# A change to a kernel

A Trainium2 kernel in raw Bass. Each change is traced through the code before it is run; then its result is given, and at the end why.

## The inputs

From the reference program:

~~~python
D_MODEL = 1024
BATCH = 1
SEQ = 256
DEPTH = 1
CHUNK = 64
Q_BLOCK = 128
TOKEN_BLOCK = 128
EPS = 1e-6
SB_HEADS = 8
SB_HEAD_DIM = 64
SB_WIDTH = SB_HEADS * SB_HEAD_DIM
MLA_HEADS = 8
MLA_NOPE_DIM = 64
MLA_ROPE_DIM = 32
MLA_QK_DIM = MLA_NOPE_DIM + MLA_ROPE_DIM
MLA_V_DIM = 64
MLA_Q_RANK = 384
MLA_KV_RANK = 256
MLA_WIDTH = MLA_HEADS * MLA_V_DIM
ROPE_THETA = 10000.0
MIX_WIDTH = SB_WIDTH + MLA_WIDTH
IN_SPLITS = (SB_WIDTH, 2 * SB_WIDTH, 3 * SB_WIDTH,
             3 * SB_WIDTH + MLA_Q_RANK,
             3 * SB_WIDTH + MLA_Q_RANK + MLA_KV_RANK)
IN_PROJ_WIDTH = 3 * SB_WIDTH + MLA_Q_RANK + MLA_KV_RANK + MLA_ROPE_DIM
PEER_HEADS = 8
PEER_N_KEYS = 128
PEER_N_EXPERTS = PEER_N_KEYS * PEER_N_KEYS
PEER_KEY_DIM = 256
PEER_HALF_DIM = PEER_KEY_DIM // 2
PEER_TOPK = 16
DEPTH_2 = 2
GRID_W = 64
CTX_LEN = 256
FOURIER_WIDTH = D_MODEL // 4
FOURIER_GROUPS = 4
FOURIER_GROUP_DIM = FOURIER_WIDTH // FOURIER_GROUPS
DIFF_WIDTH = D_MODEL - FOURIER_WIDTH
def setup_inputs(seed=0):
    out = dict(first_inputs(seed))
    for name, value in second_inputs(seed + 1).items():
        if name != "x":
            out[name + "_2"] = value
    return out
def setup_inputs(seed=0):
    import zlib
    import numpy as np
    out = dict(_drawn_inputs(seed))
    spreads = {}
    factors = {'cq_norm': 5.559,
     'ckv_norm': 3.715,
     'q_norm': 4.879,
     'k_norm': 4.94,
     'sb_out_norm': 4.996,
     'mla_out_norm': 5.003,
     'ffn_norm': 8.0,
     'peer_w_q': 4.932,
     'peer_sub_keys': 4.917,
     'peer_u': 5.431,
     'peer_v': 4.919,
     'mix_norm_g_2': 2.792,
     'ev_lambda_q2_2': 8.0,
     'ev_lambda_k2_2': 8.0,
     'ev_subln_g_2': 25.98,
     'od_pw1_b_2': 43.292,
     'od_dw_b_2': 34.499,
     'od_ln_g_2': 91.336,
     'od_ln_b_2': 200.0,
     'od_pw2_b_2': 156.907,
     'ada_b_2': 3.474,
     'ffn_norm_g_2': 8.0,
     'ev_lambda_q1_2': 6.025,
     'ev_lambda_k1_2': 3.77}
    for name, (base, spread) in spreads.items():
        noise = np.random.default_rng([zlib.crc32(name.encode()), seed]).standard_normal(out[name].shape)
        drawn = base * np.exp(spread * noise) if base else spread * noise
        out[name] = __import__('jax').numpy.asarray(drawn.astype(out[name].dtype))
    for name, factor in factors.items():
        out[name] = (out[name] * factor).astype(out[name].dtype)
    return out
~~~

## The kernel

This version passes the check below. Parts that the changes do not touch are left out, as marked.

~~~python
from contextlib import ExitStack
import numpy as np
import concourse.bass as bass
from concourse import mybir
ALU = mybir.AluOpType
ACT = mybir.ActivationFunctionType
F32 = mybir.dt.float32
F32R = mybir.dt.float32r
I32 = mybir.dt.int32
U32 = mybir.dt.uint32
AX = mybir.AxisListType
P = 128
T = 256
TB = T // P
D = 1024
KC = D // P
# ... lines 17 to 22 left out
J = 128
UT = J // 2
H2, VD = 6, 128
S2 = 2 * T
FF = 2816
NF = FF // P
# ... lines 29 to 36 left out
SLOT = 1024
NB = 4
LAMBDA_INIT = 0.2
FF_PEEL, FF_UNROLL, FF_LOOPS = 3, 4, 4
# ... lines 41 to 53 left out
    for layer in range(2):
# ... lines 55 to 83 left out
def plan_groups():
# ... lines 85 to 100 left out
    g += [("norm", 4)] + [("wo", c) for c in range(4)]
    g += [("norm", 5)] + [("pq", c) for c in range(8)]
    g += [("ss", tb, q) for tb in range(TB) for q in range(4)]
    g += [("u", c) for c in range(UT // 2)]
    g += [("rt", 0), ("rt", 1)]
    g += [("u", c) for c in range(UT // 2, UT)]
# ... lines 107 to 114 stand in the diff
    g += [("rt2", p) for p in range(3)] + [("eo", c) for c in range(4)]
    g.append(("norm", 8))
    g += [(x, 0, f) for f in range(NF) for x in ("fa", "fb")]
    g.append(("norm", 9))
# ... lines 119 to 124 left out
TILES = plan_tiles()
GROUPS = plan_groups()
TILE_NO = {name: n for n, name in enumerate(TILES)}
# ... lines 128 to 139 left out
def split_no(n):
    return sum(t[0] in BY_POOL + BY_DVE for t in TILES[:n])
def pool_no(n):
    return sum(by_pool(t) for t in TILES[:n])
def dve_no(n):
    return split_no(n) - pool_no(n)
def at(it, per, value, n):
    v = value(n)
    return v if it is None else it * (value(n + per) - v) + v
# ... lines 149 to 154 stand in the diff
LAST_TILE["f", 0] = TILE_NO["ef", 1]
for _l in range(2):
    for _f in range(NF):
        LAST_TILE["fa", _l, _f] = TILE_NO["a", _l, _f]
        LAST_TILE["fb", _l, _f] = TILE_NO["b", _l, _f]
# ... lines 160 to 175 left out
def build(nc, d):
    with ExitStack() as ctx:
        def sb(name, shape, dt=F32):
            return ctx.enter_context(nc.sbuf_tensor(name, shape, dt))
        def sem(name):
            return ctx.enter_context(nc.semaphore(name))
# ... lines 182 to 184 left out
        wh = sb("wh", [P, 2, SLOT], F32R)
        wl = sb("wl", [P, 2, SLOT], F32R)
# ... lines 187 to 192 left out
        fgh, fgl = (nc.alloc_sbuf_tensor_at(name, [P, 2, T], F32R, offset=arena_at + 4 * (J * T - n * 2 * T))
# ... lines 194 to 210 left out
        acc_all = ctx.enter_context(nc.psum_tensor("acc_all", [P, 2048], F32))
        acc = [acc_all[:, 512 * i:512 * (i + 1)] for i in range(4)]
# ... lines 213 to 242 left out
        mixed = a1["mixed"].rearrange("p (c t) -> p c t", t=T)
# ... lines 244 to 275 left out
        hch, hcl = (nc.alloc_sbuf_tensor_at(name, [P, KC, T], F32R, offset=arena_at + 4 * a3_at[place][0])
# ... lines 277 to 279 left out
        hc = a3["hc"].rearrange("p (c t) -> p c t", t=T)
        kall = a3["kall"].rearrange("p (h s) -> p h s", h=H2)
# ... lines 282 to 293 left out
        mix2 = a3["mix2"].rearrange("p (c t) -> p c t", t=T)
# ... lines 295 to 305 left out
        tile_ready = [sem(f"tile_ready{i}") for i in range(NS)]
        high_ready = sem("high_ready")
        low_by_pool, low_by_dve = sem("low_by_pool"), sem("low_by_dve")
        tile_used = sem("tile_used")
# ... lines 310 to 315 stand in the diff
        bank_full = [sem(f"bank_full{i}") for i in range(NB)]
        bank_drained = [sem(f"bank_drained{i}") for i in range(NB)]
        x_loaded = [sem(f"x_loaded{q}") for q in range(4)]
        ones_made, gain_loaded = sem("ones_made"), sem("gain_loaded")
# ... lines 320 to 326 left out
        normed = sem("normed")
# ... lines 328 to 353 left out
        x_added = sem("x_added")
# ... lines 355 to 375 left out
        def used(eng, n, it=None, per=0):
            eng.wait_ge(tile_used, at(it, per, split_no, n + 1))
        def split_high(n, it=None, per=0):
            eng, q = nc.scalar, split_no(n)
            s, u = use(n, NS)
            eng.wait_ge(tile_ready[s], at(it, per, lambda m: 16 * (m // NS + 1), n))
            if q >= 2:
                eng.wait_ge(tile_used, at(it, per, split_no, n) - 1)
            nc.scalar.activation(wh[:, q % 2, :], ring[:, s, :], ACT.Copy).then_inc(high_ready, 1)
        def split_low(eng, n, it=None, per=0):
            q = split_no(n)
            eng.wait_ge(high_ready, at(it, per, split_no, n) + 1)
            if q >= 2:
                eng.wait_ge(tile_used, at(it, per, split_no, n) - 1)
# ... lines 390 to 392 left out
        def low_ready(eng, n, it=None, per=0):
            if by_pool(TILES[n]):
                eng.wait_ge(low_by_pool, at(it, per, pool_no, n) + 1)
            else:
                eng.wait_ge(low_by_dve, at(it, per, dve_no, n) + 1)
        def is_split(n):
            return n < len(TILES) and TILES[n][0] in BY_POOL + BY_DVE
        def full(eng, name):
            b = GROUP_NO[name] % NB
            if name in LAST_TILE:
                used(eng, LAST_TILE[name])
            else:
                eng.wait_ge(bank_full[b], bank_fills(name))
            return psr[b]
        def drains(ins, name):
            return ins.then_inc(bank_drained[GROUP_NO[name] % NB], 1)
# ... lines 409 to 434 left out
        def _(sp):
            src = {"in": d["w_in"], "wo": d["w_o"], "pq": d["w_q"],
                   "sk": d["sub_keys"], "u": d["peer_u"], "v": d["peer_v"],
                   "ek": d["ev_k"], "ev": d["ev_v"], "eq": d["ev_q"], "ef": d["ev_f"], "eo": d["ev_o"],
                   "pw1": d["pw1"], "pw2": d["pw2"]}
            def released(n, it=None, per=0):
                kind, c = TILES[n][0:2]
                if is_split(n):
# ... lines 443 to 448 stand in the diff
                name = TILES[n]
                if n >= NS:
                    released(n - NS, it, per)
                if name[0] in ("a", "b", "d"):
# ... lines 453 to 457 left out
                sp.dma_start(ring[:, n % NS, 0:a.shape[1]], a).then_inc(tile_ready[n % NS], 16)
            for q in range(4):
                sp.dma_start(x[:, 2 * q:2 * q + 2, :], d["x"][:, 2 * q:2 * q + 2, :]).then_inc(x_loaded[q], 16)
            sp.dma_start(prm[:, 0:KC], d["params"][:, 0:KC]).then_inc(gain_loaded, 16)
            load(0)
            load(1)
            sp.dma_start(prm[:, KC:], d["params"][:, KC:]).then_inc(small_loaded, 16)
            load(2)
            sp.dma_start(cst[:, :], d["consts"]).then_inc(small_loaded, 16)
            load(3)
            sp.dma_start(pos_i[:, :], d["positions"]).then_inc(small_loaded, 16)
            def load_ada(m, it=None):
                if m >= 2:
                    sp.wait_ge(ada_used, m - 1 if it is None else it * 2 + (m - 1))
                a = d["ada_w"][m] if it is None else d["ada_w"][it * 2 + m]
                sp.dma_start(ada_w[:, m % 2, :], a).then_inc(ada_in[m % 2], 16)
# ... lines 474 to 479 left out
            while n < len(TILES):
                kind = TILES[n][0]
                if n == 2 * NS:
                    for k in range(3):
                        sp.dma_start(wuq[:, k, :], d["w_uq"][k]).then_inc(latent_weights, 16)
                    for k in range(2):
                        sp.dma_start(wukv[:, k, :], d["w_ukv"][k]).then_inc(latent_weights, 16)
# ... lines 487 to 513 left out
            for q in range(4):
                sp.wait_ge(final, q + 1)
                sp.dma_start(d["out"][:, 2 * q:2 * q + 2, :], h[:, 2 * q:2 * q + 2, :]).then_inc(out_stored, 16)
            sp.wait_ge(out_stored, 64)
        @block.tensor
        def _(pe):
            mm = nc.tensor.matmul
            g_at = [0]
            def bank(name):
                assert GROUPS[g_at[0]] == name, (GROUPS[g_at[0]], name)
                b, u = use(g_at[0], NB)
                g_at[0] += 1
                if u:
                    pe.wait_ge(bank_drained[b], u)
                return psr[b]
            def fills(ins, name):
                ins.then_inc(bank_full[GROUP_NO[name] % NB], 1)
            def tile(*name):
                s, u = use(TILE_NO[name], NS)
                pe.wait_ge(tile_ready[s], 16 * (u + 1))
                return ring[:, s, :]
# ... lines 535 to 542 left out
            def raw_product(n, out, width, start=True, sums=None, turn=0):
# ... lines 544 to 546 left out
                pe.wait_ge(high_ready, split_no(n) + 1)
                for k in range(KC):
                    if sums is not None and k % 2 == 0:
                        pe.wait_ge(squares, squares_before(sums) + k // 2 + 1)
                        for c in (k, k + 1):
                            last = mm(ps[:, 0:T], ones, sq[:, c * T:(c + 1) * T], start=(c == 0), stop=(c == KC - 1),
                                      skip_group_check=True)
                        if k == KC - 2:
                            fills(last, ("norm", sums))
                        pe.wait_ge(raw_low, 4 * turn + k // 2 + 1)
# ... lines 557 to 561 left out
                for k in range(KC):
                    last = mm(out[:, 0:cols], wl[:, b, k * P:(k + 1) * P], raw_h[:, k, 0:cols], start=False, stop=True,
                              skip_group_check=True)
                last.then_inc(tile_used, 1)
            def w8(t):
                return t.rearrange("p (k n) -> p k n", k=KC)
            def features(ps, kind, c, src, chunks=(0, 1), ready=None):
                for m in chunks:
                    w = w8(tile(kind, 2 * c + m))
                    for k in range(KC):
                        if ready is not None and m == 0 and k % 2 == 0:
                            pe.wait_ge(ready, k // 2 + 1)
# ... lines 574 to 580 stand in the diff
                    return mm(out, w, a, start=start, stop=stop, skip_group_check=True)
                pe.wait_ge(high_ready, at(it, per, split_no, n) + 1)
                for q, (out, cols, hi, lo) in enumerate(products):
                    if turn is not None and q % 2 == 0 and q < KC:
                        pe.wait_ge(h_low, 4 * turn + q // 2 + 1)
                    one(out, wh[:, b, cols], hi, start=(q in starts))
                    if not low_first:
                        one(out, wh[:, b, cols], lo)
                low_ready(pe, n, it, per)
                for out, cols, hi, lo in products:
# ... lines 591 to 597 stand in the diff
                return hch[:, k, :], hcl[:, k, :]
            def split_features(kind, c, groups, turn=None, chunks=(0, 1)):
                banks = [(bank(name), parts) for name, parts in groups]
                for m in chunks:
                    split_product(TILE_NO[kind, 2 * c + m],
                                  [(ps[:, m * T:(m + 1) * T], chunk(k), *parts(k)) for ps, parts in banks for k in range(KC)],
                                  range(0, KC * len(banks), KC) if m == 0 else (), turn=turn if m == 0 else None)
                return banks[0][0]
            def split_tokens(tiles, width, blocks):
                at_k, starts = 0, range(0)
                for n in tiles:
                    per = SLOT // width
# ... lines 610 to 619 left out
            def h_parts(k):
# ... lines 621 to 662 left out
            pe.wait_ge(normed, 1)
            latent("uq", wuq, cqn, 3, 384)
            project_in(1)
            pe.wait_ge(normed, 2)
# ... lines 667 to 689 left out
            for i, new, one, two_, three, four in attention_rounds():
# ... lines 691 to 715 left out
                if three is not None:
# ... lines 717 to 722 left out
                    outputs(acc[1], lambda tb: sbv[:, tb, 64 * three:64 * three + 64], two["pa"][:, three % 2, :], three)\
                        .then_inc(o_done, 1)
                if four is not None:
                    if four % 2 == 0 and four:
                        pe.wait_ge(mo_moved, four // 2)
                    drained(pe, ("pT", four))
# ... lines 729 to 738 stand in the diff
                    if c == m == 0:
                        raw_product(n, psr[GROUP_NO["pq", 0] % NB][:, 0:T], T, sums=5, turn=0)
                        bank(("pq", 0))
                    else:
                        ps = bank(("pq", c)) if m == 0 else psr[GROUP_NO["pq", c] % NB]
# ... lines 744 to 789 left out
            def expert_out(it=None, first=False):
                for j in range(KC):
# ... lines 792 to 794 left out
                    pe.wait_ge(high_ready, at(it, KC, split_no, n) + 1)
                    def products(act_part, weights, start=False, stop=False):
                        for tb in range(TB):
                            for half in range(2):
                                last = mm(sums[2 * tb + half][:, :], act_part[:, j, tb * P:(tb + 1) * P],
                                          weights[:, w, half * 512:(half + 1) * 512], start=start, stop=stop,
                                          skip_group_check=True)
# ... lines 802 to 805 left out
                    products(hh, wl, stop=True).then_inc(tile_used, 1)
# ... lines 807 to 809 left out
            for q in range(4):
# ... lines 811 to 817 left out
                                                   vtok[:, 2 * tb + c // 4, c % 4 * P:(c % 4 + 1) * P], ident)
                fills(last, ("vt", q))
            for m in range(4):
                raw_product(TILE_NO["eq", m], acc[m], T + 2, sums=6 if m == 0 else None, turn=1)
# ... lines 822 to 827 stand in the diff
                ps = bank(("fy", tb))
                for n, m in enumerate(("dc", "ds")):
                    for c in range(2):
# ... lines 831 to 836 stand in the diff
            for c in range(2):
                for n, m in enumerate(("ct", "nst")):
                    for tb in range(TB):
# ... lines 840 to 845 stand in the diff
            for g in range(4):
                r, c = 64 * (g % 2), g // 2
# ... lines 848 to 855 stand in the diff
                         [(ps[:, tb * T:(tb + 1) * T], what, parts, tb) for what, parts, ps in banks for tb in range(TB)])
            split_tokens([TILE_NO["ev", 2 + m] for m in range(4)], 512,
                         [(acc[2 * s + tb][:, :], (s, tb), parts, tb) for s, parts in enumerate((hc_parts, h_parts))
                          for tb in range(TB)])
            pe.wait_ge(rotated, 2)
            for what, i in diff_order():
# ... lines 862 to 884 left out
                else:
                    pe.wait_ge(o2_moved, i + 1)
                    for tb in range(TB):
                        n = 2 * (2 * i + tb)
                        last = mm(acc[3][:, n:n + 2], osq[:, i, tb * P:(tb + 1) * P], ones[:, 0:2], start=True, stop=True,
                                  skip_group_check=True)
# ... lines 891 to 897 left out
            drained(pe, ("fw", 0))
# ... lines 899 to 901 left out
            def ffn(layer):
                per = 3 * FF_UNROLL
                def up(what, f, it, turn=None):
# ... lines 905 to 907 left out
                    if f < 2 and it is None:
                        raw_product(n, psr[b], T + 2, sums=(8, 11)[layer] if (what, f) == ("a", 0) else None, turn=(2, 4)[layer])
                        return
                    split_product(n, [(psr[b][:, 0:T], chunk(k), *h_parts(k)) for k in range(KC)], (0,), it=it, per=per, turn=turn)
                def down(f, it):
                    q = NF * layer + f
                    pe.wait_ge(fg_low, q + 1 if it is None else it * FF_UNROLL + (q + 1))
# ... lines 915 to 927 stand in the diff
            def replicas(c):
                n = PE_CONV.index(c)
                drained(pe, ("pw1", c))
                if n == 0:
# ... lines 932 to 939 left out
            def packed_conv(c):
# ... lines 941 to 943 left out
                for k in range(TAPG):
                    for b in range(4):
                        last = mm(ps[32 * b:32 * b + 32, 0:T], diag[:, n, k, 32 * b:32 * b + 32],
                                  rep[:, n % 2, b, 4 * k:4 * k + T], start=(k == 0), stop=(k == TAPG - 1),
                                  skip_group_check=True)
# ... lines 949 to 978 left out
        def _(act):
# ... lines 980 to 1022 left out
            def silu_and_lambda():
# ... lines 1024 to 1026 left out
                drains(A(small[:, 2:4], ps[:, 0:2], ACT.Exp), ("lam",))
            def h_highs(turn, shift=None, pieces=range(4)):
                for q in pieces:
                    act.wait_ge(h_made, 4 * turn + q + 1)
# ... lines 1031 to 1039 left out
            def highs_after(*names):
                for name in names:
                    if is_split(TILE_NO[name] + 2):
                        split_high(TILE_NO[name] + 2)
            def latent_ready(what):
                for hf in range(2):
                    for tb in range(TB):
# ... lines 1047 to 1054 left out
                        drains(ins, (what, tb, hf))
# ... lines 1056 to 1059 left out
            for c in IN_ORDER:
# ... lines 1061 to 1082 left out
                drains(ins, ("in", c))
# ... lines 1084 to 1100 left out
            for i, new, one, two_, three, four in attention_rounds():
                if two_ is not None:
# ... lines 1103 to 1115 left out
                    drains(ins, ("s", two_))
                if three is not None:
# ... lines 1118 to 1120 left out
                    drains(A(two["PT"][:, three % 2, :], ps[:, 0:ATT], ACT.Copy), ("pT", three))
# ... lines 1122 to 1130 left out
                if new is not None:
                    ps = full(act, ("qkT", new))
                    drains(A(qkT[0:QKD, new, :], ps[0:QKD, :], ACT.Copy), ("qkT", new))
                if three is not None and three % 2:
                    act.wait_ge(o_done, three + 1)
                    A(sbT[:, three // 2, :], acc[1][:, 0:T], ACT.Copy).then_inc(o_moved, 1)
# ... lines 1137 to 1139 left out
                if four is not None and four % 2:
                    act.wait_ge(mo_done, four + 1)
                    A(mlaT[:, four // 2, :], acc[3][:, 0:T], ACT.Copy).then_inc(mo_moved, 1)
# ... lines 1143 to 1146 left out
            norm(5, x[:, :, :], KC, [], prev=("norm", 4), piece_ready=lambda q: drained(act, ("wo", q)),
# ... lines 1148 to 1156 left out
            for c in range(2, 8):
                highs_after(("pq", 2 * c), ("pq", 2 * c + 1))
                ps = full(act, ("pq", c))
                drains(A(qT[:, 2 * c:2 * c + 2, :], ps[:, :], ACT.Copy), ("pq", c))
            split_high(TILE_NO["u", 0])
            split_high(TILE_NO["u", 1])
            for tb in range(TB):
                for q in range(4):
                    ps = full(act, ("ss", tb, q))
                    drains(A(sc[:, tb, 4 * q:4 * q + 4, :], ps[:, :].rearrange("p (m n) -> p m n", n=NKEY), ACT.Copy),
# ... lines 1167 to 1185 left out
            for n in range(2):
                ps = full(act, ("rt", n))
                A(rT[:, 3, n * P:(n + 1) * P], ps[:, 2 * P:3 * P], ACT.Copy, scale=-1.0)
                drains(A(rT[:, 0:3, n * P:(n + 1) * P], ps[:, 0:3 * P].rearrange("p (q t) -> p q t", q=3), ACT.Copy),
# ... lines 1190 to 1231 left out
            for half in range(2):
                drains(A(vtok[:, half, :], full(act, ("vs", half))[:, :], ACT.Copy), ("vs", half))
# ... lines 1234 to 1244 left out
            for c in range(1, 3):
                if c == 2:
                    highs_after(("eq", 2 * c), ("eq", 2 * c + 1))
                    ps = full(act, ("q", c))
                    drains(A(qf[:, 2 * c:2 * c + 2, :], ps[:, :].rearrange("p (h t) -> p h t", h=2), ACT.Copy), ("q", c))
                if c == 1:
                    norm(7, ctxT[:, :, :], KC, [(late_loaded, 32), (h_low, 12)], prev=("norm", 6))
            highs_after(("ef", 0), ("ef", 1))
            ps = full(act, ("f", 0))
            drains(A(fT[:, :, :], ps[:, :].rearrange("p (h t) -> p h t", h=2), ACT.Copy), ("f", 0))
            rootof(7)
            for tb in range(TB):
                ps = full(act, ("fy", tb))
# ... lines 1258 to 1271 stand in the diff
            for what, s in (("v2", 2), ("vc", 0)):
                ps = full(act, (what, "B"))
                drains(A(vall[:, s:s + 2, 512:768], ps[:, :].rearrange("p (b n) -> p b n", b=2), ACT.Copy), (what, "B"))
            highs_after(("ev", 2), ("ev", 3))
            used(act, TILE_NO["ev", 5])
            for s in range(4):
                A(vall[:, s, 0:512], acc[s][:, :], ACT.Copy).then_inc(values_in, 1)
            for what, i in diff_order():
                if what == "s2":
                    b = i % 2
                    act.wait_ge(neg_max2, i + 1)
                    for c in range(2):
# ... lines 1284 to 1287 left out
                        drains(A(E01[c][i % 3], ps[:, :], ACT.Exp, scale=SBD ** -0.5,
# ... lines 1289 to 1291 left out
                elif what == "aT":
# ... lines 1293 to 1295 left out
                    A(aT[i // 2 % 2][:, :, (i % 2) * P:(i % 2 + 1) * P],
                      acc[i % 2][:, :].rearrange("p (s t) -> p s t", s=4), ACT.Copy).then_inc(aT_moved, 1)
                elif what == "o2":
                    act.wait_ge(o2_made, i + 1)
                    A(osq[:, i, :], acc[2][:, 0:T], ACT.Square)
                    A(oT[:, i, :], acc[2][:, 0:T], ACT.Copy).then_inc(o2_moved, 1)
            act.wait_ge(o_means, 1)
            A(small[:, 20:32], small[:, 8:20], ACT.Sqrt).then_inc(o_root, 1)
            def ffn(layer):
                per = 3 * FF_UNROLL
# ... lines 1306 to 1309 left out
                def step(f, it=None):
                    b = GROUP_NO["fa", layer, f] % NB
                    raw = f < 2 and it is None
                    if raw:
                        turn, shift = (3, 5)[layer], mod(layer, 3)
# ... lines 1315 to 1324 left out
                        act.wait_ge(gated, NF * layer + f + 1)
                        A(fgh[:, f, :], fg[:, f, :], ACT.Copy).then_inc(fg_high, 1)
# ... lines 1327 to 1341 left out
                    A(fgh[:, f % 2, :], fg[:, f % 2, :], ACT.Copy).then_inc(fg_high, 1)
# ... lines 1343 to 1373 left out
            def replicas(c):
# ... lines 1375 to 1377 left out
                for b in range(4):
                    act.wait_ge(rep_made, 4 * n + b + 1)
                    A(rep[:, n % 2, b, :], acc[b][:, 0:REPW], ACT.Copy).then_inc(rep_moved, 1)
            for what, c in conv_order():
# ... lines 1382 to 1385 left out
                elif what == "conv":
                    ps = full(act, ("conv", c))
                    drains(A(cv[:, c, :], ps[:, 0:T], ACT.Identity, bias=par("dw_b")[:, c:c + 1]), ("conv", c))
            norm(10, xc[:, :, :], KC, [], prev=("norm", 9), piece_ready=lambda q: act.wait_ge(centred, q + 1))
            rootof(10)
            for q in range(4):
                if q < 3:
                    act.wait_ge(ln_made, q + 1)
                else:
                    act.wait_ge(normed, 6)
# ... lines 1396 to 1403 left out
        def _(dve):
# ... lines 1405 to 1407 left out
            def norm(k, n=D, out=None):
# ... lines 1409 to 1415 left out
                drains(TS(ms[:, :], ps[:, 0:T], 1.0 / n, EPS, ALU.mult, ALU.add), ("norm", k))
# ... lines 1417 to 1423 left out
            def normalise(turn, gain, shift=None, between={}, inverse=None, k=None):
                def piece(q):
# ... lines 1426 to 1429 left out
                    for c in (2 * q, 2 * q + 1):
                        ins = STT(out=h[:, c, :], in0=x[:, c, :], scalar=gain[:, c:c + 1], in1=source,
                                  op0=ALU.mult, op1=ALU.mult)
                        if c == 7 and k is not None:
                            drains(ins, ("norm", k))
# ... lines 1435 to 1437 left out
                def low(q):
                    dve.wait_ge(h_high, 4 * turn + q + 1)
# ... lines 1440 to 1467 left out
            def raw_lows(turn, gain, q):
                dve.wait_ge(raw_high, 4 * turn + q + 1)
# ... lines 1470 to 1557 left out
            for i, new, one, two_, three, four in attention_rounds():
# ... lines 1559 to 1569 left out
                if one is not None:
                    ps = full(dve, ("t", one))
                    drained(dve, ("z", one))
                    drains(TT(two["la"][:, one % 2, :], ps[:, 0:ATT], two["dd"][:, one % 2, :], ALU.add), ("t", one))
                if new is not None:
# ... lines 1575 to 1581 left out
                    drains(TT(two["dd"][:, b, :], ps[:, 0:ATT], sp_, ALU.subtract), ("z", new))
# ... lines 1583 to 1593 left out
            for c in range(4):
                ps = full(dve, ("wo", c))
                xs = x[:, 2 * c:2 * c + 2, :]
                drains(TT(xs, ps[:, :].rearrange("p (c t) -> p c t", c=2), xs, ALU.add), ("wo", c))
                drained(dve, ("wo", c))
# ... lines 1599 to 1606 left out
            for c in range(2):
                ps = full(dve, ("pq", c))
                drains(TT(qT[:, 2 * c:2 * c + 2, :], ps[:, :].rearrange("p (c t) -> p c t", c=2),
# ... lines 1610 to 1630 left out
            for tb in range(TB):
# ... lines 1632 to 1642 left out
                TT(r_b[:, :, :], r_b[:, :, :], small[:, 40:48].unsqueeze(2).broadcast_to([P, PH, TOPK]),
                   ALU.subtract).then_inc(router_max, 1)
# ... lines 1645 to 1714 left out
            def c_lows(j, it=None):
# ... lines 1716 to 1718 left out
                TT(hl[:, j % KC, :], part, hh[:, j % KC, :], ALU.subtract).then_inc(c_low, 1)
# ... lines 1720 to 1734 left out
            for half in range(2):
                drains(V.tensor_copy(vtok[:, 2 + half, :], full(dve, ("vs", 2 + half))[:, :]), ("vs", 2 + half))
            shift_low(1, mod(0, 0))
            for q in range(4):
                ps = full(dve, ("vt", q))
                xs = x[:, 2 * q:2 * q + 2, :]
                drains(TT(xs, ps[:, :].rearrange("p (c t) -> p c t", c=2), xs, ALU.add), ("vt", q))
# ... lines 1742 to 1758 left out
            for n in range(2):
                for c in range(3):
                    if n or c == 2:
                        drained(dve, ("qk"[n], c))
                src = (qf, kall[:, :, T:S2])[n]
# ... lines 1764 to 1769 stand in the diff
                ins = TT(src, src, rot[:, :, :], ALU.add)
                ins.then_inc(rotated, 1)
                dve.wait_ge(rotated, n + 1)
# ... lines 1773 to 1792 left out
            TS(small[:, 8:20], acc[3][:, 0:4 * H2:2], 1.0 / VD, EPS, ALU.mult, ALU.add).then_inc(o_means, 1)
# ... lines 1794 to 1799 left out
            for p_ in range(3):
                piece = slice(p_ * 512, (p_ + 1) * 512)
                ps = full(dve, ("rt2", p_))
                drains(STT(out=a3["mix2"][:, piece], in0=a3["oT"][:, piece], scalar=subln, in1=ps[:, :],
                           op0=ALU.mult, op1=ALU.mult), ("rt2", p_))
            shift_low(2, mod(0, 3))
            for c in range(4):
# ... lines 1807 to 1811 left out
                drains(ins, ("eo", c))
# ... lines 1813 to 1818 left out
            def ffn(layer):
                per = 3 * FF_UNROLL
                def rescale_a(f):
# ... lines 1822 to 1824 left out
                    drains(TT(fs[:, f, :], psr[b][:, 0:T], rinv[:, :], ALU.mult), ("fa", layer, f))
                def step(f, it=None):
# ... lines 1827 to 1831 left out
                    if f < 2 and it is None:
                        def rescale_b():
                            used(dve, TILE_NO["b", layer, f])
                            raw_shift(small[:, 10 + f:11 + f], psr[bb])
                            drains(TT(fg[:, f, :], psr[bb][:, 0:T], rinv[:, :], ALU.mult), ("fb", layer, f))
# ... lines 1837 to 1841 left out
                        def gated_low():
                            dve.wait_ge(fg_high, q)
                            TT(fgl[:, f, :], fg[:, f, :], fgh[:, f, :], ALU.subtract).then_inc(fg_low, 1)
# ... lines 1845 to 1862 left out
                    nc.vector.nop().then_inc(gated, 1)
                    dve.wait_ge(fg_high, q if it is None else it * FF_UNROLL + q)
                    TT(fgl[:, f % 2, :], fg[:, f % 2, :], fgh[:, f % 2, :], ALU.subtract).then_inc(fg_low, 1)
                over_ff(dve, step)
# ... lines 1867 to 1874 stand in the diff
                    if layer == 0 and f % 2 and f >= 3:
                        dve.wait_ge(x_added, f - 1)
                        raw_lows(3, gsc[:, 3, :], f // 2 - 1)
            norm(8)
# ... lines 1879 to 1888 left out
            def gate(c):
                if c < 2:
# ... lines 1891 to 1894 left out
                    TT(csig[:, c, :], acc[2 * c + 1][:, 0:T], rinv[:, :], ALU.mult).then_inc(rescaled, 1)
# ... lines 1896 to 1903 left out
                drains(STT(out=upad[:, c, PADL:PADL + T], in0=ps[:, 0:T], scalar=pb[:, 2 * c:2 * c + 1],
                           in1=csig[:, c % 2, :], op0=ALU.add, op1=ALU.mult), ("pw1", c))
            chunks = range(PE_CONV[0])
            def convolve(k0, k1):
                n = len(chunks)
                with dve.Fori(k0, k1) as k:
                    for i, c in enumerate(chunks):
                        dve.wait_ge(dve_step, k * n + (st.n + i - k0 * n - n + 1))
# ... lines 1912 to 1932 left out
            drains(TS(ms[:, :], ps[:, 0:T], 1.0 / D, None, ALU.mult), ("mean", 0))
# ... lines 1934 to 1945 left out
            for q in range(4):
# ... lines 1947 to 1951 left out
                ins.then_inc(ln_made if q < 3 else normed, 1)
            shift_low(4, mod(1, 3))
            for c in range(4):
# ... lines 1955 to 1959 left out
                drains(ins, ("pw2", c))
# ... lines 1961 to 1976 left out
        def _(pool):
# ... lines 1978 to 1998 left out
                                                  ALU.is_equal, ALU.mult)
                ins.then_inc(rows_by_pool, 1)
            peer_added(pool)
# ... lines 2002 to 2009 stand in the diff
            pieces = [(i, k) for i in range(len(PE_CONV)) for k in range(2)]
            half = TAPG * 4 // 2
            def diagonal(n):
                for _ in range(min(n, len(pieces))):
# ... lines 2014 to 2057 left out
def _by_tiles(w):
    k, n = w.shape
    return np.ascontiguousarray(w.reshape(k // P, P, n // P, P).transpose(2, 1, 0, 3)).reshape(n // P, P, -1)
# ... lines 2061 to 2068 left out
def kernel(**inputs):
# ... lines 2070 to 2072 left out
    w_in = np.zeros((D, 2304), np.float32)
    w_in[:, 0:2208] = a["w_in"][0]
    w_tiles = _by_tiles(w_in)
# ... lines 2076 to 2083 left out
    fw = a["ev_fourier_w_2"][0].reshape(2, 2, 64, 64).transpose(1, 2, 0, 3).reshape(P, P)
    dw = np.zeros((4 * TAPG, KC, P), np.float32)
    dw[:CONV] = a["od_dw_w_2"][0].reshape(CONV, KC, P)
    params = {
# ... lines 2088 to 2099 left out
        "k_norm": np.broadcast_to(a["k_norm"], (P, QKD)), "fw": fw,
    }
    c1, c2 = constants()
    arrays = {
        "x": _feature_major(a["x"]), "ctx": _feature_major(a["ctx_2"]).reshape(P, -1),
# ... lines 2105 to 2111 stand in the diff
            a["peer_sub_keys"][0].transpose(3, 1, 0, 2).reshape(P, 2, 1024).transpose(1, 0, 2)),
        "peer_u": np.ascontiguousarray(
            a["peer_u"][0].reshape(P, J, KC, P).transpose(1, 3, 2, 0)).reshape(J, P, -1),
        "peer_v": np.ascontiguousarray(a["peer_v"][0].reshape(P, J, D).transpose(1, 0, 2)),
        "ada_w": np.ascontiguousarray(
# ... lines 2117 to 2130 left out
~~~

## The check

Each version is built for the chip and then run in the instruction-level simulator with its race detector on. The run must end, and the outputs must be finite and agree with the reference within bounds. A version can fail by a data race, a semaphore race, a deadlock, NaN or inf, wrong values, a read of memory that it has not written, or a refusal by the build. The simulator fills memory that was never written with NaN and refuses most reads of bytes that still belong to an earlier tile.

## Change 1, to the kernel above

~~~diff
--- before.py
+++ after.py
@@ -107,8 +107,8 @@
     g += [("g", c) for c in range(T // GB)]
     g += [("vs", q) for q in range(4)] + [("vt", q) for q in range(4)]
     g += [("norm", 6), ("q", 2), ("f", 0), ("norm", 7)]
-    g += [("fy", 0), ("fy", 1), ("fz", 0), ("fw", 0)]
-    for c in range(3):
+    g += [("k", 0), ("fy", 0), ("fy", 1), ("fz", 0), ("kc", 0), ("fw", 0)]
+    for c in range(1, 3):
         g += [("k", c), ("kc", c)]
     g += [("v2", "B"), ("vc", "B")]
     g += [("s2", i, c) for i in range(2 * H2) for c in range(2)]
@@ -149,6 +149,7 @@
 LAST_TILE = {("u", c): TILE_NO["u", 2 * c + 1] for c in range(UT)}
 LAST_TILE |= {(k, c): TILE_NO[k, 2 * c + 1] for k, n in (("in", 9), ("pq", 8), ("pw1", 8)) for c in range(n)}
 LAST_TILE |= {(g, c): TILE_NO[k, 2 * c + 1] for g, k in (("k", "ek"), ("kc", "ek"), ("q", "eq")) for c in range(3)}
+del LAST_TILE["k", 0]
 LAST_TILE["in", 4] = TILE_NO["in", 11]
 LAST_TILE |= {(g, "B"): TILE_NO["ev", 1] for g in ("v2", "vc")}
 LAST_TILE |= {("vs", q): TILE_NO["v", J - 1] for q in range(4)}
@@ -310,6 +311,8 @@
         h_made = sem("h_made")
         h_high, h_low = sem("h_high"), sem("h_low")
         hc_high, hc_low = sem("hc_high"), sem("hc_low")
+        wo_first = sem("wo_first")
+        chunk_done = sem("chunk_done")
         c_high, c_low = sem("c_high"), sem("c_low")
         gated = sem("gated")
         fg_high, fg_low = sem("fg_high"), sem("fg_low")
@@ -443,6 +446,10 @@
                     low_ready(sp, n, it, per)
                 elif kind == "sk":
                     full(sp, ("ss", 1, 2 * c + 1))
+                elif kind == "wo" and c < 4:
+                    sp.wait_ge(wo_first, c + 1)
+                elif kind == "wo":
+                    full(sp, ("wo", c - 4))
                 else:
                     full(sp, (kind, c // 2))
             def load(n, it=None, per=0):
@@ -574,7 +581,8 @@
                         last = mm(ps[:, m * T:(m + 1) * T], w[:, k, :], src[:, k, :],
                                   start=(k == 0), stop=(k == KC - 1))
                 return last
-            def split_product(n, products, starts=(), low_first=False, it=None, per=0, turn=None, weights_move=False):
+            def split_product(n, products, starts=(), low_first=False, it=None, per=0, turn=None, weights_move=False,
+                              release=True):
                 b = split_no(n) % 2
                 def one(out, w, a, start=False, stop=False):
                     a, w = (w, a) if weights_move else (a, w)
@@ -591,7 +599,9 @@
                     if low_first:
                         one(out, wh[:, b, cols], lo)
                     last = one(out, wl[:, b, cols], hi, stop=True)
-                last.then_inc(tile_used, 1)
+                if release:
+                    last.then_inc(tile_used, 1)
+                return last
             def chunk(k, width=P):
                 return slice(k * P, k * P + width)
             def hc_parts(k):
@@ -729,10 +739,21 @@
                     outputs(acc[3], lambda tb: vt[:, tb, four, :], two["PT"][:, four % 2, :], four).then_inc(mo_done, 1)
             norm(3, 4)
             norm(4, 4)
+            def output_half(ps, n, k0):
+                w = tile("wo", n).rearrange("p (k n) -> p k n", k=4)
+                for m in range(2):
+                    for k in range(4):
+                        last = mm(ps[:, m * T:(m + 1) * T], w[:, k, m * P:(m + 1) * P], mixed[:, k0 + k, :],
+                                  start=(k0 + m + k == 0), stop=(k0 + k == 7), skip_group_check=True)
+                return last
+            pe.wait_ge(normed, 3)
+            wo_banks = []
+            for c in range(4):
+                wo_banks.append(bank(("wo", c)))
+                output_half(wo_banks[c], c, 0).then_inc(wo_first, 1)
             pe.wait_ge(normed, 4)
             for c in range(4):
-                ps = bank(("wo", c))
-                fills(features(ps, "wo", c, mixed), ("wo", c))
+                fills(output_half(wo_banks[c], 4 + c, 4), ("wo", c))
             for c in range(2):
                 for m in range(2):
                     n = TILE_NO["pq", 2 * c + m]
@@ -822,6 +843,11 @@
             split_features("eq", 2, [(("q", 2), h_parts)], turn=2)
             split_features("ef", 0, [(("f", 0), h_parts)])
             norm(7, KC)
+            def keys_of(ps, m, parts, release):
+                return split_product(TILE_NO["ek", m], [(ps[:, m * T:(m + 1) * T], chunk(k), *parts(k)) for k in range(KC)],
+                                     (0,) if m == 0 else (), release=release)
+            k0 = bank(("k", 0))
+            keys_of(k0, 0, h_parts, False)
             pe.wait_ge(late_loaded, 32)
             drained(pe, ("f", 0))
             for tb in range(TB):
@@ -831,6 +857,7 @@
                         last = mm(ps[:, (2 * n + c) * P:(2 * n + c + 1) * P], fT[:, c, tb * P:(tb + 1) * P], c2[m],
                                   start=True, stop=True)
                 fills(last, ("fy", tb))
+            fills(keys_of(k0, 1, h_parts, False), ("k", 0))
             ps = bank(("fz", 0))
             drained(pe, ("fy", 0))
             drained(pe, ("fy", 1))
@@ -840,6 +867,9 @@
                         last = mm(ps[:, c * T:(c + 1) * T], Y[:, tb, (2 * n + c) * P:(2 * n + c + 1) * P],
                                   c2[m][:, tb * T:(tb + 1) * T], start=(n + tb == 0), stop=(n + tb == 2))
             fills(last, ("fz", 0))
+            pe.wait_ge(hc_low, 1)
+            kc0 = bank(("kc", 0))
+            keys_of(kc0, 0, hc_parts, True)
             ps = bank(("fw", 0))
             drained(pe, ("fz", 0))
             fw = par("fw").rearrange("p (c n) -> p c n", c=2)
@@ -848,8 +878,8 @@
                 last = mm(ps[r:r + 64, c * T:(c + 1) * T], fw[r:r + 64, c, :], ZT[r:r + 64, c, :],
                           start=True, stop=True)
             fills(last, ("fw", 0))
-            pe.wait_ge(hc_low, 1)
-            for c in range(3):
+            keys_of(kc0, 1, hc_parts, True)
+            for c in range(1, 3):
                 split_features("ek", c, [(("k", c), h_parts), (("kc", c), hc_parts)])
             banks = [(what, parts, bank((what, "B"))) for what, parts in (("v2", h_parts), ("vc", hc_parts))]
             split_tokens([TILE_NO["ev", m] for m in range(2)], 256,
@@ -915,13 +945,25 @@
                     split_product(TILE_NO["d", layer, f],
                                   [(acc[c // 2][:, (c % 2) * T:(c % 2 + 1) * T], chunk(c), fgh[:, f % 2, :], fgl[:, f % 2, :])
                                    for c in range(KC)], range(0, KC, 2) if f == 0 else (), it=it, per=per)
+                def last_down():
+                    n = TILE_NO["d", layer, NF - 1]
+                    b, f = split_no(n) % 2, (NF - 1) % 2
+                    pe.wait_ge(fg_low, NF * (layer + 1))
+                    pe.wait_ge(high_ready, split_no(n) + 1)
+                    low_ready(pe, n)
+                    for c in range(KC):
+                        out = acc[c // 2][:, (c % 2) * T:(c % 2 + 1) * T]
+                        mm(out, wh[:, b, chunk(c)], fgh[:, f, :], start=False, stop=False, skip_group_check=True)
+                        mm(out, wh[:, b, chunk(c)], fgl[:, f, :], start=False, stop=False, skip_group_check=True)
+                        last = mm(out, wl[:, b, chunk(c)], fgh[:, f, :], start=False, stop=True, skip_group_check=True)
+                        last.then_inc(chunk_done if c < KC - 1 else tile_used, 1)
                 def step(f, it=None):
                     up("a", f, it, turn=(3, 5)[layer] if f == 2 else None)
                     up("b", f, it)
                     if f:
                         down(f - 1, it)
                 over_ff(pe, step)
-                down(NF - 1, None)
+                last_down()
                 g_at[0] += 2 * NF
             ffn(0)
             pe.wait_ge(diagonals, 2 * len(PE_CONV))
@@ -1258,14 +1300,19 @@
                 drains(A(Y[:, tb, :], ps[:, :], ACT.Copy), ("fy", tb))
             act.wait_ge(normed, 5)
             A(hch[:, :, :], hc, ACT.Copy).then_inc(hc_high, 1)
+            ps = full(act, ("k", 0))
+            drains(A(kall[:, 0:2, T:S2], ps[:, :].rearrange("p (h t) -> p h t", h=2), ACT.Copy), ("k", 0))
             ps = full(act, ("fz", 0))
             drains(A(ZT[:, :, :], ps[:, :].rearrange("p (h t) -> p h t", h=2), ACT.Copy), ("fz", 0))
-            ps = full(act, ("fw", 0))
-            drains(A(mix2[:, 6:8, :], ps[:, :].rearrange("p (h t) -> p h t", h=2), ACT.Copy), ("fw", 0))
             for c in range(3):
-                highs_after(("ek", 2 * c), ("ek", 2 * c + 1))
-                ps = full(act, ("k", c))
-                drains(A(kall[:, 2 * c:2 * c + 2, T:S2], ps[:, :].rearrange("p (h t) -> p h t", h=2), ACT.Copy), ("k", c))
+                highs_after(("ek", 2 * c))
+                if c == 0:
+                    ps = full(act, ("fw", 0))
+                    drains(A(mix2[:, 6:8, :], ps[:, :].rearrange("p (h t) -> p h t", h=2), ACT.Copy), ("fw", 0))
+                highs_after(("ek", 2 * c + 1))
+                if c:
+                    ps = full(act, ("k", c))
+                    drains(A(kall[:, 2 * c:2 * c + 2, T:S2], ps[:, :].rearrange("p (h t) -> p h t", h=2), ACT.Copy), ("k", c))
                 ps = full(act, ("kc", c))
                 drains(A(kall[:, 2 * c:2 * c + 2, 0:T], ps[:, :].rearrange("p (h t) -> p h t", h=2), ACT.Copy), ("kc", c))
             highs_after(("ev", 0), ("ev", 1))
@@ -1764,6 +1811,9 @@
                 for r in range(0, P, 64):
                     V.tensor_copy(rot[r:r + 32, :, :], src[r + 32:r + 64, :, :])
                     ins = V.tensor_copy(rot[r + 32:r + 64, :, :], src[r:r + 32, :, :])
+                    if n == 0 and r == 0:
+                        dve.wait_ge(hc_high, 1)
+                        TT(hcl[:, :, :], hc, hch[:, :, :], ALU.subtract).then_inc(hc_low, 1)
                 st.do(ins)
                 TT(rot[:, :, :], rot[:, :, :], c2["sin"].unsqueeze(1).broadcast_to([P, H2, T]), ALU.mult)
                 st.do(TT(src, src, c2["cos"].unsqueeze(1).broadcast_to([P, H2, T]), ALU.mult))
@@ -1867,8 +1917,11 @@
                 split_low(nc.vector, TILE_NO["d", layer, NF - 1])
                 if layer == 0:
                     shift_low(3, mod(1, 0))
-                used(dve, TILE_NO["d", layer, NF - 1])
                 for f in range(KC):
+                    if f < KC - 1:
+                        dve.wait_ge(chunk_done, (KC - 1) * layer + f + 1)
+                    else:
+                        used(dve, TILE_NO["d", layer, NF - 1])
                     STT(out=x[:, f, :], in0=acc[f // 2][:, (f % 2) * T:(f % 2 + 1) * T],
                         scalar=mod(layer, 5)[:, f:f + 1], in1=x[:, f, :], op0=ALU.mult, op1=ALU.add)\
                         .then_inc(x_added, 1)
@@ -2002,8 +2055,6 @@
             pool.dma_start(a3["cst2"], d["consts2"]).then_inc(late_loaded, 16)
             pool.dma_start(a3["ctx"], d["ctx"]).then_inc(late_loaded, 16)
             lows(TILE_NO["eq", 4], 4)
-            pool.wait_ge(hc_high, 1)
-            nc.gpsimd.tensor_tensor(hcl[:, :, :], hc, hch[:, :, :], ALU.subtract).then_inc(hc_low, 1)
             lows(TILE_NO["ek", 0], 12)
             drained(pool, ("eo", 3))
             dw = par("dw_p").rearrange("p (c n) -> p c n", c=len(PE_CONV))
@@ -2105,7 +2156,8 @@
         "positions": np.ascontiguousarray(a["positions"].reshape(TB, P).T.astype(np.int32)),
         "consts": c1, "consts2": c2,
         "params": np.ascontiguousarray(np.concatenate([params[n] for n, _ in PARAMS], 1)),
-        "w_in": w_tiles, "w_o": _by_tiles(a["w_o"][0]), "w_q": _by_tiles(a["peer_w_q"][0]),
+        "w_in": w_tiles, "w_o": np.ascontiguousarray(
+            a["w_o"][0].reshape(2, 4, P, 4, 2 * P).transpose(0, 3, 2, 1, 4)).reshape(8, P, -1), "w_q": _by_tiles(a["peer_w_q"][0]),
         "w_uq": a["w_uq"][0].reshape(3, P, 768),
         "w_ukv": a["w_ukv"][0].reshape(2, P, 1024),
         "sub_keys": np.ascontiguousarray(
~~~

### Trace

1. Hunks in order.
- `plan_groups`: `("k",0)` moves ahead of `fy`, and `("kc",0)` goes between `fz` and `fw`.
- `del LAST_TILE["k", 0]`: that group is now signalled by `bank_full`.
- New semaphores `wo_first` and `chunk_done`.
- SP `released`: new rules for `wo` tiles.
- `split_product`: a `release` flag and a return value.
- PE: `output_half` runs over four held `wo` banks.
- PE: `keys_of` is interleaved with the Fourier products.
- PE: `last_down` signals per chunk.
- ACT: order of the `k`, `fz`, `fw` and `kc` drains, and of the `ek` highs.
- DVE: makes `hcl` inside the rotation.
- DVE: adds to `x` per chunk, on `chunk_done`.
- Pool: loses the `hcl` subtraction.
- Host: `w_o` layout.

2. Group order. PE calls `bank` for k0, fy0, fy1, fz, kc0, fw, then k1, kc1, k2, kc2, which is the new list. With NB = 4 and k0 in bank b, fy0, fy1 and fz take b+1, b+2 and b+3; kc0 takes b and fw takes b+1. kc0 needs k0 drained, which ACT does before `fz`. fw needs fy0 drained, done earlier still. k1 follows fy1, kc1 follows fz, k2 follows kc0 and kc2 follows fw. No bank wait points forward.

3. The signal for k0. `full(act, ("k", 0))` now waits on `bank_full`, and `fills(keys_of(k0, 1, h_parts, False), ("k", 0))` makes one increment. The body of `bank_fills` is left out; whether it counts the groups outside `LAST_TILE` cannot be read here. kc0 stays in `LAST_TILE` and is released by ek1's `tile_used`, which the second `kc0` call increments. The pairing agrees on the printed lines.

4. Do the held split buffers block? ek0 and ek1 occupy both `wh`/`wl` slots through four calls. Only the `hc_parts` calls release, ek0 before ek1, so `tile_used` keeps its order. ACT's `highs_after(("ek", 0))` splits ek2 and needs ek0 released; that needs `hc_low`, which needs DVE, which needs `hc_high`, which ACT issued earlier. ACT then drains fw, for which PE needs only `fz` drained. `highs_after(("ek", 1))` waits for ek1, which PE runs after fw. The chain ends.

5. The accumulation in k0. Call m=0 starts only at q=0, clearing the bank's bits; call m=1 has no start and lands on columns 256..511, whose bits are clear, so it overwrites first. The `fy` matmuls in between use other banks. The values hold.

6. `hcl` on DVE. At n=0, r=0 DVE waits `hc_high` 1. ACT reaches that after fy0, fy1 and `normed` 5; PE's fy depends on k0's first half, fed by highs issued after ef and by Pool's lows. Pool no longer waits for `hc_high`, so those lows can proceed. The q2 drain that DVE needs is earlier on ACT. `st.do(ins)` still names the r=64 copy, because `ins` is not rebound to the subtraction. PE's `hc_low` wait covers `hch` transitively. The arena places of `hcl` and `kall` are left out; no printed line shows an overlap.

7. `w_o`. The host reshape gives tile 4·half + c, holding `[p, k, n]` with four row chunks and 256 columns. `output_half(ps, c, 0)` uses `mixed` chunks 0..3, and `output_half(ps, 4 + c, 4)` uses chunks 4..7. Output chunk 2c+m gets columns 256c+128m, as before. `start=(k0 + m + k == 0)` is true once per bank; m=1 overwrites on clear bits, and the second half adds. The shape remains 8 × 128 × 1024.

8. Banks and tiles for `wo`. All four banks are held; wo2 and wo3 follow the norm3 and norm4 statistics, which DVE drains without needing `wo`. Tiles 0..3 are released at `wo_first` c+1, and tiles 4..7 at the full signal of group c-4, both after the last read of the slot. First halves wait `normed` 3 only; which half of `mixed` that covers is in left-out DVE lines, though `sb` leads `mla` in the rounds. No fault follows from the printed code.

9. `last_down` counts. It waits `fg_low` NF·(layer+1), equal to the old q+1. Chunks 0..6 raise `chunk_done`; chunk 7 raises `tile_used` once. DVE waits 7·layer + f + 1: layer 0 asks 1..7 and layer 1 asks 8..14. For f=7 it uses `used`. Each wait names exactly one increment, so the semaphore arithmetic is right.

10. Which banks do the two sides touch? `acc` slices are 512 fp32 wide, one 2 KiB bank each. PE writes `acc[c // 2][:, (c % 2) * T:(c % 2 + 1) * T]` with T = 256, so chunks 0 and 1 share bank 0, 2 and 3 bank 1, 4 and 5 bank 2, 6 and 7 bank 3. After chunk 0, `chunk_done` is 1. DVE passes its f=0 wait and reads `acc[0][:, 0:256]` on 128 partitions. PE goes straight on to chunk 1: three matmuls into `acc[0][:, 256:512]`, on the same 128 partitions.

11. Does anything keep the read of chunk 0 away from the writes of chunk 1? PE waits on nothing inside the `for c` loop; its waits on `fg_low`, `high_ready` and `low_ready` all come before chunk 0. DVE waits only for chunk 0. The removed `used(dve, TILE_NO["d", layer, NF - 1])` was what held every DVE read behind all the matmuls. Bytes are disjoint, but the Trainium skill's PSUM page says that a TensorE write and a VectorE read in one bank and quadrant collide even at disjoint columns, and that the hardware does not arbitrate.

12. The other trips. f=2 reads bank 1 while chunk 3 may write it, f=4 bank 2 beside chunk 5, and f=6 bank 3 beside chunk 7. Odd f is safe against later chunks, which are in other banks. DVE could arrive late in layer 0 through `shift_low(3, mod(1, 0))`, but that is timing and not order. In layer 1 that call is skipped, and the last printed DVE work before the loop is `split_low`, whose result PE needs first, so the overlap is likely in time as well. Other printed pairs sharing a bank, such as `acc[1]` under `if three is not None and three % 2`, are read only once both halves are finished.

13. Weighing. The key interleaving, the `wo` halves, the host layout and the counts close, save for left-out helper lines. The per-chunk additions leave four bank-sharing pairs per layer with no order between PE's writes and DVE's reads. The first expected failure is a PSUM bank conflict in layer 0's final down product. The remaining doubt is whether the detector reports conflicts at disjoint columns of one bank.

Verdict before the run: it fails with a data race (chance of passing: 24 in 100).

### Result

The version failed with a data race.

~~~text
PsumBankConflict: PSUM bank conflict (core 0): DVE READ(acc_all) and the earlier PE WRITE(acc_all) both use PSUM bank 4, partitions 0-31, and nothing orders them: the earlier instruction is PE instruction #8465 and engine DVE is only synchronized with PE instructions through #8462.
Prior Instruction I-5387 :  PE Matmult out=[dt.float32@acc_all_set+256:[[2048, 128], [1, 256]]] in=[dt.float32r@fgh_49_set+256:[[512, 128], [1, 256]], dt.float32r@wl_set+1152:[[2048, 128], [1, 128]]] start_tensor_calc=False stop_tensor_calc=True tile_size=(128, 128) tile_position=(0, 0)  update:S[chunk_done]++1
Current Instruction I-11705 : DVE TensorScalarPtr wait:S[chunk_done]>=1 out=[dt.float32@x_set:[[2048, 128], [1, 256]]] in=[dt.float32@acc_all_set:[[2048, 128], [1, 256]], dt.float32@ada_set+80:[[192, 128], [2, 1]], dt.float32@x_set:[[2048, 128], [1, 256]]] op0=AluOpType.mult reverse0=False op1=AluOpType.add reverse1=False apply_transpose=False is_tensor_scalar_addr=False is_scalar_tensor_tensor=True is_tensor_tensor_scan=False negate_second_output=False  update:S[x_added]++1
~~~

## Trying a fix

Steps 10 to 12 found this. DVE's `chunk_done`>=1 admits the chunk 0 read at PE #8462; PE #8465, the prior matmult at `acc_all_set+256`, is chunk 1's last. Each wait must cover its bank's odd chunk; waiting in DVE also mends the other pairs and layer 1.

~~~diff
--- before.py
+++ after.py
@@ -1919,6 +1919,6 @@
                     shift_low(3, mod(1, 0))
                 for f in range(KC):
-                    if f < KC - 1:
-                        dve.wait_ge(chunk_done, (KC - 1) * layer + f + 1)
+                    if f < KC - 2:
+                        dve.wait_ge(chunk_done, (KC - 1) * layer + f // 2 * 2 + 2)
                     else:
                         used(dve, TILE_NO["d", layer, NF - 1])
~~~

DVE asks 2, 2, 4, 4, 6, 6 in layer 0 and 9, 9, 11, 11, 13, 13 in layer 1; chunks 6 and 7 wait for `tile_used`. PE still makes seven increments per layer, in order, so every bank is finished before its reads. No wait points forward. The remaining risk is a second fault behind the first, in layer 1 or in a left-out line that relied on the old single wait. Chance of passing: 86 in 100.

The patched version passed the check.

The run confirms the order in both layers; the patched version was not run on a chip. The patch cures the fault. "Each wait must cover its bank's odd chunk" is too strong: a PE wait before the odd chunk would also order the two. Given up is the overlap of each even chunk's addition with the odd chunk's matmuls; overlap between banks stays. The seven signals per layer remain.

## Why change 1 failed

The deciding rule is bank by quadrant, not bytes: the message names a bank and partitions, and the Trainium skill's PSUM page says that disjoint columns of one bank still collide. Before the change, `used(dve, TILE_NO["d", layer, NF - 1])` held every read behind the whole product.

A chip would be harmed if the accesses overlap in time: the page gives `PSUM_COLLISION`, status 1004 and wrong read data. No chip run is shown.

The trace in hindsight. The forecast was right. Steps 10 and 11 decided it. Step 10's "chunks 0 and 1 share bank 0" is false as a physical number: the message says bank 4; the pairing is right. Step 12's "f=2 reads bank 1" has the same slip, as have its banks 2 and 3; banks 5, 6 and 7 follow from the 512-word slices.

The result settles step 13's doubt: the detector does report disjoint columns. It also places the first conflict in layer 0, at f=0; the message names no later pair and nothing in layer 1. Steps 3, 6 and 8 rested partly on left-out lines (`bank_fills`, the arena places, the `mixed` writers); the patched version keeps those parts unchanged, and it passed the check.

To carry over. When a wait for a whole PSUM product is split into per-piece signals, check every read against every write of the producer to that bank and quadrant, not merely to the columns being read. Either the read waits for a signal that comes after the write, or the producer waits for the read before it makes the write.
